# A change to a kernel

A Trainium2 kernel in Tile for eight cores. Each change is traced through the code before it is run; then its result is given, and at the end why.

## The inputs

From the reference program:

~~~python
D_MODEL = 1024
BATCH = 1
SEQ = 1024
DEPTH = 2
D_MIX = 1024
W_GRP = D_MIX // 4
HEAD_DIM = 64
N_HEADS = W_GRP // HEAD_DIM
NSA_DK = 64
CMP_STRIDE = 16
CMP_BLOCK = 2 * CMP_STRIDE
CMP_HIDDEN = 128
SEL_BLOCK = 64
N_SEL = 16
WINDOW = 512
Q_BLOCK = 128
REL_BUCKETS = 32
REL_MAX_EXACT = REL_BUCKETS // 2
REL_MAX_DIST = 128
SGU_CHUNK = 128
CONV_WIDTH = 31
RWKV_LORA = 32
RWKV_GN_EPS = 64e-5
RWKV_SHIFT_W = 3 * W_GRP + 2 * RWKV_LORA
PLE_DIM = 256
NORM_EPS = 1e-6
NEG = -1e30
FORCE = 1e4
PROJ_WIDTHS = [
    W_GRP, NSA_DK, NSA_DK, NSA_DK, NSA_DK, NSA_DK, NSA_DK, 3 * N_HEADS, W_GRP,
    W_GRP, W_GRP, W_GRP,
    W_GRP, W_GRP, W_GRP,
    RWKV_SHIFT_W, W_GRP,
]
N_IN = sum(PROJ_WIDTHS)
kernel_name = "hybrid_nsa_gmlp_conformer_rwkv7_block"
_drawn_inputs = setup_float32
def setup_float32(seed: int = 0) -> dict:
    key = jax.random.key(0)
    ks = iter(jax.random.split(key, 40))
    nrm = lambda shape, s=1.0: s * jax.random.normal(next(ks), shape, jnp.float32)
    D, L, C, H = DEPTH, RWKV_LORA, W_GRP, N_HEADS
    return {
        "x": nrm((BATCH, SEQ, D_MODEL)),
        "p": nrm((DEPTH, BATCH, SEQ, PLE_DIM)),
        "rel_bias": nrm((REL_BUCKETS, N_HEADS), 0.5),
        "w_in": nrm((D, D_MODEL, N_IN), D_MODEL ** -0.5),
        "w_out": nrm((D, D_MIX, D_MODEL), D_MIX ** -0.5),
        "g_pre": 1.0 + nrm((D, D_MODEL), 0.05),
        "g_post": 1.0 + nrm((D, D_MODEL), 0.05),
        "nsa_pos": nrm((D, 2, CMP_BLOCK, NSA_DK), 0.1),
        "nsa_w1": nrm((D, 2, CMP_BLOCK * NSA_DK, CMP_HIDDEN), (CMP_BLOCK * NSA_DK) ** -0.5),
        "nsa_w2": nrm((D, 2, CMP_HIDDEN, NSA_DK), CMP_HIDDEN ** -0.5),
        "sgu_ln_g": 1.0 + nrm((D, C), 0.05),
        "sgu_ln_b": nrm((D, C), 0.02),
        "sgu_w": nrm((D, H, SGU_CHUNK, SGU_CHUNK), SGU_CHUNK ** -0.5),
        "sgu_b": 1.0 + nrm((D, H, SGU_CHUNK), 0.05),
        "conv_w": nrm((D, CONV_WIDTH, C), CONV_WIDTH ** -0.5),
        "conv_b": nrm((D, C), 0.02),
        "conv_ln_g": 1.0 + nrm((D, C), 0.05),
        "conv_ln_b": nrm((D, C), 0.02),
        "conv_pw": nrm((D, C, C), C ** -0.5),
        "conv_pw_b": nrm((D, C), 0.02),
        "rwkv_mu": jax.random.uniform(next(ks), (D, RWKV_SHIFT_W), jnp.float32),
        "rwkv_w0": -2.0 + nrm((D, C), 1.0),
        "rwkv_w_up": nrm((D, L, C), 0.5 * L ** -0.5),
        "rwkv_a0": nrm((D, C), 0.1),
        "rwkv_a_up": nrm((D, L, C), 0.5 * L ** -0.5),
        "rwkv_k_k": 0.85 + nrm((D, C), 0.05),
        "rwkv_k_a": 1.0 + nrm((D, C), 0.05),
        "rwkv_r_k": nrm((D, H, HEAD_DIM), 0.1),
        "rwkv_gn_g": 1.0 + nrm((D, C), 0.05),
        "rwkv_gn_b": nrm((D, C), 0.02),
        "ple_proj": nrm((D, PLE_DIM, D_MODEL), PLE_DIM ** -0.5),
        "ple_gate": nrm((D, D_MODEL, D_MODEL), D_MODEL ** -0.5),
    }
def setup_float32(seed=0):
    import zlib
    import numpy as np
    out = dict(_drawn_inputs(seed))
    spreads = {}
    factors = {'nsa_pos': 3.336,
     'sgu_ln_g': 3.616,
     'sgu_ln_b': 8.0,
     'conv_b': 3.284,
     'conv_ln_b': 6.59,
     'conv_pw_b': 4.051,
     'rwkv_k_k': 3.085,
     'rwkv_gn_b': 4.047}
    for name, (base, spread) in spreads.items():
        noise = np.random.default_rng([zlib.crc32(name.encode()), seed]).standard_normal(out[name].shape)
        drawn = base * np.exp(spread * noise) if base else spread * noise
        out[name] = __import__('jax').numpy.asarray(drawn.astype(out[name].dtype))
    for name, factor in factors.items():
        out[name] = (out[name] * factor).astype(out[name].dtype)
    return out
def setup_inputs():
    return {k: jnp.asarray(v).astype(jnp.bfloat16) for k, v in setup_float32(0).items()}
~~~

## The kernel

This version passes the check below. Parts that the changes do not touch are left out, as marked.

~~~python
import math
import numpy as np
import ml_dtypes
import concourse.bass as bass
import concourse.tile as tile
from concourse import mybir
from concourse.kernels.custom_comms.mesh import tile_mesh_allgather_device
F32 = mybir.dt.float32
BF = mybir.dt.bfloat16
ACT = mybir.ActivationFunctionType
ALU = mybir.AluOpType
AX = mybir.AxisListType
GROUPS = [list(range(8))]
NEG = -1e30
NC = 8
SHIFT = 1040
VL = 2176
E05 = math.exp(-0.5)
GC = math.sqrt(2.0 / math.pi)
def input_shard_spec():
    a = ("core_a", "core_b", "hbm")
    return {"x": (None, a, None), "p": (None, None, a, None)}
def _bucket(n):
    n = np.maximum(n, 0)
    nf = np.maximum(n, 16).astype(np.float32)
    large = 16 + (np.log(nf / np.float32(16)) / np.float32(math.log(8.0)) * np.float32(16)).astype(np.int32)
    large = np.minimum(large, 31)
    return np.where(n < 16, n, large)
# ... lines 29 to 51 left out
def kernel(tc, ins, outs):
# ... lines 53 to 69 left out
    vec_d = nc.dram_tensor("vec_d", [4, VL], BF)
    from contextlib import ExitStack
    with ExitStack() as es:
        cp = es.enter_context(tc.tile_pool(name="cp", bufs=1))
        wp = es.enter_context(tc.tile_pool(name="wp", bufs=1))
        sp = es.enter_context(tc.tile_pool(name="sp", bufs=1))
        pr_ = es.enter_context(tc.tile_pool(name="pr", bufs=3, space=bass.MemoryType.PSUM))
        pa_ = es.enter_context(tc.tile_pool(name="pa", bufs=1, space=bass.MemoryType.PSUM))
        po = es.enter_context(tc.tile_pool(name="po", bufs=1, space=bass.MemoryType.PSUM))
        pb_ = es.enter_context(tc.tile_pool(name="pb", bufs=1, space=bass.MemoryType.PSUM))
        pw_ = es.enter_context(tc.tile_pool(name="pw", bufs=1, space=bass.MemoryType.PSUM))
        def mr_(shape=(128, 512), dt=F32, name="mr"):
            return alloc(pr_, shape, dt, "r", name, 3)
        aflip = [0]
        def mm(shape=(128, 512), dt=F32, name="mm"):
            aflip[0] ^= 1
            return (ma if aflip[0] else mc)(shape, dt, name)
        def ma(shape=(128, 512), dt=F32, name="mm"):
            return alloc(pa_, shape, dt, "a", name, 1)
        def mc(shape=(128, 512), dt=F32, name="mm"):
            return alloc(pa_, shape, dt, "c", name, 1)
        def mo(shape=(128, 512), dt=F32, name="mo"):
            return alloc(po, shape, dt, "po", name, 1)
        wb = [0]
        F2S = []
        def mw(shape=(128, 512), dt=F32, name="mw"):
            wb[0] = 1
            return alloc(pw_, shape, dt, "w", name, 1)
        def mb(shape=(128, 512), dt=F32, name="mb"):
            return alloc(pb_, shape, dt, "b", name, 1)
        ALIAS = {"x1": "every2", "xin": "mix", "tz": "NMQ", "rk": "sq", "DT": "sq", "x1T": "hT", "ysq": "sq", "bon": "lw", "every0": "every2", "mT": "hd", "hal": "kk0", "tc_": "cvt0", "pph": "TT", "zs": "TT", "zm": "NMQ", "swT": "sw", "k1": "Kt"}
        def t_(shape, dt, name):
            return alloc(sp, shape, dt, ALIAS.get(name, name), name, 1)
        HOP = {"PE": 0.18, "DVE": 0.13, "ACT": 0.13, "POOL": 0.13, "SP": 1.0, "CC": 0.3}
# ... lines 104 to 109 left out
        def alloc(pool, shape, dt, tag, name, bufs):
            t = pool.tile(list(shape), dt, tag=tag, name=name) if bufs == 1 else pool.tile(list(shape), dt, tag=tag, bufs=bufs, name=name)
            key = t[:].name
            hist = slots.setdefault(tag, [])
            if len(hist) >= bufs:
                old = hist[-bufs]
                e = max(wr.get(old, (0.0, ""))[0], rd.get(old, 0.0)) + 0.15
                wr[key] = (e, "")
            hist.append(key)
            return t
        def is_ap(x):
            return hasattr(x, "space") and hasattr(x, "name") and hasattr(x, "free_size")
        class Op:
            def __init__(self, eng, name, fn, a, k, pin=True):
                self.t0 = None
                self.eng, self.opname, self.fn, self.a, self.k, self.pin = eng, name, fn, a, k, pin
                aps = [x for x in list(a) + [v for n, v in k.items() if n not in ("accum_out", "out")] if is_ap(x)]
                outs_ = [k[n] for n in ("out", "accum_out") if n in k and is_ap(k[n])]
                if "out" not in k and aps:
                    outs_.append(aps[0])
                    aps = aps[1:]
                self.w, self.r = outs_, aps
                self.wn = [x.name for x in outs_]
                self.rn = [x.name for x in aps]
                self.dur = self.cost()
            def as_(self, t, suffix):
                self.wn = [n + suffix if n == t[:].name else n for n in self.wn]
                return self
# ... lines 138 to 173 left out
            def start(self):
                return max(free[self.eng], self.ready())
# ... lines 176 to 200 left out
            def emit(self):
                r = self.fn(*self.a, **self.k)
                if self.pin:
                    tc.keep_in_program_order(r)
                if self.eng == "POOL":
                    lastpool[0] = r.ins
        class Gather(Op):
            def __init__(self, out_, in_, stream=None):
                self.t0 = None
                self.eng, self.o, self.i, self.stream = "POOL", out_, in_, stream
                self.wn, self.rn = [out_.name], [in_.name]
                self.dur = 0.1
            def commit(self, s):
                free["POOL"] = s + 0.1
                rd[self.i.name] = max(rd.get(self.i.name, 0.0), s + 1.0)
                nb = 2.0
                for d in self.o.shape:
                    nb *= d
                b = max(dmaq[0], s + 0.6)
                dmaq[0] = b + nb / 360e3
                wr[self.o.name] = (dmaq[0] + 1.3, "CC")
            def emit(self):
                with tc.issue_after(lastpool[0]):
                    tile_mesh_allgather_device(tc, self.o, self.i, "R p f -> S p R f", replica_groups=GROUPS, stream=self.stream)
        def gather(o, i, stream=None):
            return Gather(o, i, stream)
        class need:
            def __init__(self, L, f):
                self.L, self.f = L, f
            def ok(self):
                return any(g in self.L.done for g in self.f.split("|"))
        class Pin:
            def __init__(self, eng, name):
                self._e, self._n = eng, name
            def __getattr__(self, n):
                f = getattr(self._e, n)
                return lambda *a, **k: Op(self._n, n, f, a, k)
        V, S, G, T, Q = Pin(nc.vector, "DVE"), Pin(nc.scalar, "ACT"), Pin(nc.gpsimd, "POOL"), Pin(nc.tensor, "PE"), Pin(nc.sync, "SP")
        dma = Q.dma_start
        def rsqrt(out_, in_, n):
            yield G.tensor_tensor(out_, in_, mhalf[:, 0:n], ALU.pow)
        x_sb = sp.tile([128, 1024], F32, name="x_sb")
        xin = t_([128, 1024], BF, "xin")
        CB = cp.tile([128, cb.shape[1]], BF, name="CB")
        CBa = cp.tile([128, 384], BF, name="CBa")
        smalls = [cp.tile([12, 128], BF, name=f"small{i}") for i in range(2)]
        tapsm = [cp.tile([64, 128], BF, name=f"tapsm{i}") for i in range(2)]
        IDb = CBa[:, 0:128]
        ANTI = CBa[:, 128:256]
        M_LT, M_LE = CB[:, 0:128], CB[:, 128:256]
        LEV = [CB[:, 640 + 128 * j: 768 + 128 * j] for j in range(7)]
        LEVT = [CB[:, 512:640]]
        rb = cp.tile([33, 4], BF, name="rb")
        ones = cp.tile([128, 128], BF, name="ones")
        mhalf = cp.tile([128, 8], F32, name="mhalf")
        every1 = cp.tile([128, 16, 514], BF, name="every1")
        Sall = cp.tile([128, 8, 2, 64], BF, name="Sall")
        cat = cp.tile([65, 128], BF, name="cat")
        pay = cp.tile([128, 514], BF, name="pay")
        pay2 = cp.tile([128, 384], BF, name="pay2")
        S0 = cp.tile([128, 2, 128], BF, name="S0")
        hid = cp.tile([128, 2, 64], BF, name="hid")
        vc = cp.tile([64, 65], BF, name="vc")
        kcT = cp.tile([97, 64], BF, name="kcT")
        qS = cp.tile([97, 4, 128], BF, name="qS")
        qW = cp.tile([97, 4, 128], BF, name="qW")
        wkS = cp.tile([97, 8, 128], BF, name="wkS")
        wkW = cp.tile([97, 5, 128], BF, name="wkW")
        zE = cp.tile([128, 7, 128], BF, name="zE")
        everyZ = cp.tile([128, 9, 7], BF, name="everyZ")
        zl = cp.tile([128, 7], BF, name="zl")
        halfid = cp.tile([128, 64], BF, name="halfid")
        SM = [cp.tile([128, 12], F32, name=f"sm{i}") for i in range(2)]
        SMB = [cp.tile([128, 64], BF, name=f"smb{i}") for i in range(2)]
        CF = cp.tile([128, cf.shape[1]], F32, name="CF")
        C_EX, C_IN, C_SU, W2 = CF[:, 0:128], CF[:, 128:256], CF[:, 256:384], CF[:, 384:386]
        WMK = CB[:, 1536:1664]
        SHM = CBa[:, 256:384]
        hkR = cp.tile([128, 4, 2, 128], BF, name="hkR")
        hkc_ = cp.tile([64, 4, 128], BF, name="hkc")
        oh_s = wp.tile([33, VL], BF, tag="Wg", name="oh_s")
        vec_s = wp.tile([4, VL], BF, tag="Wp", name="vec_s")
        ROWSA = [("rwkv_mu", 832), ("rwkv_k_k", 256), ("rwkv_k_a", 256)]
        ROWSB = [("rwkv_r_k", 256), ("rwkv_gn_g", 256), ("rwkv_gn_b", 256), ("sgu_ln_g", 256), ("sgu_ln_b", 256),
                 ("conv_ln_g", 256), ("conv_ln_b", 256), ("g_post", 1024)]
        PIECES = (("WR", 0, 2444, 3276), ("WA", 0, 0, 908), ("Wo", 512, 3276, 3532), ("Wo", 0, 1676, 2188),
# ... lines 287 to 289 left out
        LY = [Layer(), Layer()]
# ... lines 291 to 294 left out
        def walloc(L, i, t):
            w = {"WR": 832, "WA": 908, "Wo": 1024, "Wg": 1024}[t]
            if t == "WR":
                big = alloc(wp, [128, 6656], BF, "WR", f"WR{i}", 1)
                L.wt[t] = big[:, 0:8 * 832].rearrange("p (k c) -> p k c", k=8)
            else:
                L.wt[t] = alloc(wp, [128, 8, w], BF, t, f"{t}w{i}", 1)[:]
        def loadw(i, n, step=1):
            L = LY[i]
            t, o, a, b = PIECES[n]
            wsrc = ins["w_in"][i].rearrange("(k p) n -> p k n", p=128)
            for k0 in range(0, 8, step):
                yield dma(L.wt[t][:, k0:k0 + step, o:o + b - a], wsrc[:, k0:k0 + step, a:b])
        def loadrows(i, spec, tag):
            L = LY[i]
            tot = sum(w for _, w in spec)
            rows = alloc(wp, [128, tot], BF, tag, f"{tag}{i}", 1)
            c0 = 0
            for nm, w in spec:
                L.P[nm] = rows[:, c0:c0 + w]
                c0 += w
                a = ins[nm][i]
                src = a.rearrange("a b -> (a b)") if len(a.shape) == 2 else a
                yield dma(L.P[nm], src.unsqueeze(0).to_broadcast([128, src.shape[0]]))
        def load_lora(i):
            lo = alloc(wp, [65, 512], BF, "lora", f"lora{i}", 1)
            yield G.memset(lo[:], 0.0)
            yield dma(lo[0:32, 0:256], ins["rwkv_w_up"][i, :, :])
            yield dma(lo[32:64, 256:512], ins["rwkv_a_up"][i, :, :])
            yield dma(lo[64:65, 0:256], ins["rwkv_w0"][i, :].unsqueeze(0))
            yield dma(lo[64:65, 256:512], ins["rwkv_a0"][i, :].unsqueeze(0))
            LY[i].lo = lo
        def load_w1(i):
            L = LY[i]
            L.w1 = alloc(wp, [128, 32, 128], BF, "w1", f"w1_{i}", 1)
            for a in range(2):
                for q in range(0, 32, 8):
                    yield dma(L.w1[64 * a:64 * a + 64, q:q + 8, :], ins["nsa_w1"][i, a].rearrange("(q d) n -> d q n", d=64)[:, q:q + 8, :])
            L.w2t = cp.tile([128, 2, 64], BF, name=f"w2_{i}")
            yield dma(L.w2t[:], ins["nsa_w2"][i].rearrange("a p d -> p a d"))
            L.pos = t_([64, 64], BF, "pos")
            yield dma(L.pos[:], ins["nsa_pos"][i].rearrange("a q d -> (a q) d"))
        def load_misc(i):
            L = LY[i]
# ... lines 339 to 351 left out
        def load_out(i, which):
            L = LY[i]
            tag, nm = (("Wo", "w_out"), ("Wg", "ple_gate"))[which]
            t = alloc(wp, [128, 8, 1024], BF, tag, f"{nm}{i}", 1)
            for k in range(8):
                yield dma(t[:, k, :], ins[nm][i].rearrange("(k p) n -> p k n", p=128)[:, k, :])
            if which:
                L.Wgt = t
            else:
                L.Wout = t
        def Wc(L, k, c0, c1):
            for (t, o, a, b) in PIECES:
                if a <= c0 and c1 <= b:
                    return L.wt[t][:, k, c0 - a + o:c1 - a + o]
            raise ValueError(c0)
        def proj(L, c0, w, lhs, p_, col=0):
            for k in range(8):
                yield T.matmul(p_[:, col:col + w], lhs(k), Wc(L, k, c0, c0 + w), start=k == 0, stop=k == 7)
            return p_
        def mkgate(L, j, src):
            tt = t_([128, 256], F32, f"gtmp{int(j > 0)}")
            yield S.activation(tt[:], src, ACT.Tanh, scale=0.5)
            yield V.scalar_tensor_tensor(L.gate[:, j, :], tt[:], 1.0, src, ALU.add, ALU.mult)
        def Rgen(i):
            L = LY[i]
            P = L.P
# ... lines 378 to 380 left out
            for n in range(2):
                yield S.activation(mr_()[:], x_sb[:, 512 * n:512 * n + 512], ACT.Square, scale=1.0 / 32, accum_out=ss[:, n:n + 1])
            ms = t_([128, 1], F32, "ms")
            rs = t_([128, 1], F32, "rs")
# ... lines 385 to 393 left out
            for n in range(2):
# ... lines 395 to 397 left out
                else:
                    yield S.activation(h[:, cs], x_sb[:, cs], ACT.Copy, scale=rs[:])
            for n in range(2):
                pt = mr_((128, 4, 128), BF)
# ... lines 402 to 405 left out
                else:
                    for k in range(4, 8):
                        yield S.activation(hT[:, k, 32:160], pt[:, k - 4, :], ACT.Copy, scale=SM[i][:, k:k + 1])
            L.done.add("hT0")
            hal = t_([128, 8, 32], BF, "hal")
            yield V.tensor_copy(hal[:], hT[:, :, 128:160])
            yield gather(every0[:, 1:9].rearrange("p r k t -> p r (k t)"), hal[:].rearrange("p k t -> p (k t)"))
            yield need(LY[0], "ms")
            L.gate = t_([128, 4, 256], BF, "gate")
            L.mix = t_([128, 1024], BF, "mix")
            L.done.add("hT")
            L.done.add("ex0")
            own = lambda k: hT[:, k, 32:160]
            yield need(L, "ld_WR")
            yield need(L, "ld_rowsA")
            zA, zB = mr_(), mr_()
            yield from proj(L, 2444 + 768, 64, own, zA, 0)
            yield from proj(L, 2444 + 256, 512, own, zB, 0)
            yield from proj(L, 2444, 256, own, zA, 64)
            zs = t_([128, 832], BF, "zs")
            zm = t_([128, 832], BF, "zm")
# ... lines 427 to 463 left out
            for b in (0, 1):
                yield T.matmul(xr[:, 128 * b:128 * b + 128], zE[:, b, :], IDb, start=False, stop=b == 1, skip_group_check=True)
            yield S.activation(cat[0:32, :], plor[0:32, :], ACT.Tanh)
            yield S.copy(cat[32:64, :], plor[32:64, :])
            r_, k_, v_ = xs[:, 0:256], xs[:, 256:512], xs[:, 512:768]
# ... lines 469 to 472 left out
            tz = t_([128, 512], F32, "tz")
            yield S.activation(tz[:, 0:256], pl[:, 0:256], ACT.Tanh, scale=0.5)
            yield S.activation(tz[:, 256:512], pl[:, 256:512], ACT.Tanh, scale=0.5)
            sq = t_([128, 256], F32, "sq")
            yield S.activation(sq[:], kk0[:], ACT.Square)
            yield S.copy(xs[:, 256:768], xk[:])
            yield S.copy(xs[:, 0:256], xr[:, 0:256])
# ... lines 480 to 503 left out
            exn = t_([128, 256], BF, "exn")
            yield S.activation(exn[:], pe[:, 256:512], ACT.Exp, scale=-1.0)
            kk = t_([128, 4, 64], BF, "kk")
            yield V.tensor_tensor(kk[:], kk0[:].rearrange("p (h d) -> p h d", h=4), rn[:].unsqueeze(2).to_broadcast([128, 4, 64]), ALU.mult)
# ... lines 508 to 518 left out
            TT = t_([128, 2, 4, 128], BF, "TT")
# ... lines 520 to 525 left out
            XX, LT = [], []
# ... lines 527 to 550 left out
            NMQ = t_([128, 4, 3, 128], BF, "NMQ")
            MV = t_([128, 4, 64], BF, "MV")
# ... lines 553 to 556 left out
            DT = t_([128, 2, 128], F32, "DT")
            def nmq(hh):
                j, s = hh // 2, hh % 2
                sl = slice(64 * s, 64 * s + 64)
                p_ = mr_((128, 3, 128))
                yield T.matmul(p_[:, 0, :], TT[sl, j, 2, :], TT[sl, j, 1, :], start=True, stop=True)
                yield T.matmul(p_[:, 1:3, :], TT[sl, j, 3, :], TT[sl, j, 0:2, :], start=True, stop=True)
                yield V.tensor_tensor(NMQ[:, hh].rearrange("p a b -> p (a b)"), p_[:].rearrange("p a b -> p (a b)"), CB[:, 128:512], ALU.mult)
# ... lines 565 to 625 left out
            GH = t_([128, 2, 2, 2, 64], BF, "GH")
# ... lines 627 to 677 left out
            ysq = t_([128, 256], F32, "ysq")
            yield S.activation(ysq[:], py[:].rearrange("p h d -> p (h d)"), ACT.Square)
            ve = t_([128, 4], F32, "gve")
            yield V.tensor_reduce(ve[:], ysq[:].rearrange("p (h d) -> p h d", h=4), AX.X, ALU.add)
# ... lines 682 to 698 left out
            for n in range(2):
                cs = slice(512 * n, 512 * n + 512)
                yield S.activation(junk[:, cs], os_[n][:], ACT.Square, scale=1.0 / 32, accum_out=s2[:, n:n + 1])
                if n == 1:
                    yield V.scalar_tensor_tensor(ms[:], s2[:, 0:1], 1e-6, s2[:, 1:2], ALU.add, ALU.add)
# ... lines 704 to 729 left out
            for n in range(2):
                cs = slice(512 * n, 512 * n + 512)
                p_ = pgs[n]
                yield S.activation(th[:, cs], p_[:], ACT.Tanh, scale=0.5)
                yield V.tensor_tensor(th[:, cs], th[:, cs], L.pph[:, cs], ALU.mult)
                if i == 0:
# ... lines 736 to 744 left out
        def bonus(i):
            L = LY[i]
# ... lines 747 to 760 left out
            yield G.tensor_tensor(bon[:], bon[:], P["rwkv_gn_b"], ALU.add)
            yield G.tensor_tensor(bon[:], bon[:], L.gate[:, 3, :], ALU.mult)
            L.gg = t_([128, 256], BF, "gg")
            yield G.tensor_tensor(L.gg[:], P["rwkv_gn_g"], L.gate[:, 3, :], ALU.mult)
            L.done.add("bon")
        def lnorm(L, dst, src, gk, bk, eps, nm):
            st = t_([128, 6], F32, nm + "st")
            yield V.bn_stats(st[:], src)
            ag = t_([128, 2], F32, nm + "ag")
            yield V.bn_aggr(ag[:], st[:])
            ve = t_([128, 1], F32, nm + "ve")
            yield V.tensor_scalar(ve[:], ag[:, 1:2], eps, None, ALU.add)
            rv = t_([128, 1], F32, nm + "rv")
            yield from rsqrt(rv[:], ve[:], 1)
            t0 = t_([128, 256], BF, nm + "t0")
            yield V.tensor_scalar(t0[:], src, ag[:, 0:1], rv[:], ALU.subtract, ALU.mult)
            yield V.tensor_tensor(t0[:], t0[:], L.P[gk], ALU.mult)
            yield V.tensor_tensor(dst, t0[:], L.P[bk], ALU.add)
        def F1gen(i):
            L = LY[i]
            P = L.P
            yield need(L, "hT")
            hT = L.hT
            own = lambda k: hT[:, k, 32:160]
            yield need(L, "ld_WA")
            WA = L.wt["WA"]
            pk = mm((128, 384))
            for (c0, w, col) in ((256, 128, 0), (384, 64, 128), (512, 64, 256)):
                for k in range(8):
                    yield T.matmul(pk[0:w, col:col + 128], WA[:, k, c0:c0 + w], own(k), start=k == 0, stop=k == 7)
            yield S.copy(pay[:, 0:128], pk[:, 0:128])
            yield S.copy(pay[0:64, 128:384], pk[0:64, 128:384])
            pv = yield from proj(L, 448, 460, own, mm())
            yield S.copy(pay[:, 384:448], pv[:, 0:64])
            yield S.copy(pay[:, 449:513], pv[:, 128:192])
            yield gather(every1[:, 7:15, :], pay[:], stream="kv")
            L.done.add("kv")
            thg = t_([128, 12], F32, "thg")
            yield S.activation(thg[:], pv[:, 192:204], ACT.Tanh, scale=0.5)
            gts = t_([128, 4, 3], F32, "gts")
            yield from mkgate(L, 0, pv[:, 204:460])
            yield V.tensor_scalar(gts[:].rearrange("p h b -> p (h b)"), thg[:], 1.0, 0.5, ALU.add, ALU.mult)
            pq = mm((64, 4, 128))
            for hh in range(4):
                for k in range(8):
                    yield T.matmul(pq[:, hh, :], WA[:, k, 64 * hh:64 * hh + 64], own(k), start=k == 0, stop=k == 7)
            yield S.mul(qS[0:64], pq[:], 0.125)
            yield V.tensor_copy(qW[0:64], qS[0:64])
# ... lines 809 to 814 left out
            def neg_rows(mx, q):
                nm = t_([128, 4], BF, "nm" + sfx)
                yield V.tensor_scalar(nm[:], mx, -1e29, -1.0, ALU.max, ALU.mult)
                pr = mk((97, 4, 128))
                for hh in range(4):
                    yield T.matmul(pr[96:97, hh, :], nm[:, hh:hh + 1], IDb, start=True, stop=True)
                yield S.copy(q[96:97].rearrange("p a b -> p (a b)"), pr[96:97].rearrange("p a b -> p (a b)"))
            def finish(po_, br, dst):
                den = t_([128, 4], F32, "den" + sfx)
                yield V.tensor_scalar(den[:], po_[:, :, 64], 1e-30, None, ALU.max)
                yield V.reciprocal(den[:], den[:])
                yield V.tensor_tensor(den[:], den[:], gts[:, :, br], ALU.mult)
                yield V.tensor_tensor(dst, po_[:, :, 0:64], den[:].unsqueeze(2).to_broadcast([128, 4, 64]), ALU.mult)
            def hk(hs, j):
                a = hkR[:, hs, j, :]
                return a.rearrange("p a b -> p (a b)") if hs.stop - hs.start == 1 else a
# ... lines 831 to 847 left out
                def pv_(pT, m):
                    for hh in range(4):
                        yield T.matmul(pob[:, hh, :], pT[:, hh, :], vchunk(m), start=(m == 0 and hh == 0),
                                 stop=(m == nch - 1 and hh == 3), skip_group_check=True)
# ... lines 852 to 865 left out
                yield from pv_(*prev)
                if hook is not None:
                    yield from hook()
                yield from finish(pob, br, dst)
            return neg_rows, finish, smax, sexp
        def SELgen(i):
            L = LY[i]
            yield need(L, "F1a")
            neg_rows, finish, smax, sexp = attn_tools(L, ma, "s")
            yield V.tensor_copy(wkS[0:64], every1[0:64, bass.ds(pid, 8), 128:256])
            wvS = t_([128, 8, 65], BF, "wvS")
            yield G.tensor_copy(wvS[:], every1[:, bass.ds(pid, 8), 384:449])
            yield need(LY[0], "hk0")
            mx8 = t_([128, 4, 2], F32, "mx8")
            mx = t_([128, 4], F32, "mx")
            yield from smax(qS, wkS, 8, [((hh,), half, 4 * half, 4 * half + 4) for hh in range(4) for half in range(2)], mx8)
            yield V.tensor_reduce(mx[:], mx8[:], AX.X, ALU.max)
            yield from neg_rows(mx[:], qS)
            L.ys = t_([128, 4, 64], F32, "yt")
            yield from sexp(1, qS, wkS, lambda m: wvS[:, m, :], 8, mo((128, 4, 65)), L.ys[:], [ma])
            L.done.add("sel")
        def CWgen(i):
            L = LY[i]
            yield need(L, "F1a")
            neg_rows, finish, smax, sexp = attn_tools(L, mc, "c")
            yield need(L, "ld_w1")
            pos = L.pos
            pt = mc((128, 64), BF)
            yield T.transpose(pt[0:64, 0:64], pos[:, :], CBa[0:64, 0:64])
            yield S.copy(every1[0:64, 15, 0:32], pt[0:64, 0:32])
            pt2 = mc((128, 64))
            yield T.matmul(pt2[64:128, 0:32], pos[:, :], CBa[0:64, 32:64], start=True, stop=True)
            yield S.copy(every1[64:128, 15, 0:32], pt2[64:128, 0:32])
            hz = t_([128, 2, 64], F32, "hz")
            hth = t_([128, 2, 64], F32, "hth")
            posb = t_([128, 2], F32, "posb")
            w1, w2t = L.w1, L.w2t
            for a in range(2):
                sl = slice(64 * a, 64 * a + 64)
                ph = mc((128, 2, 72))
                kv = every1[sl, 7:16, 0:128].rearrange("p r (n q) -> p r n q", q=16)
                for part in range(2):
                    for q in range(16):
                        yield T.matmul(ph[:, part], w1[sl, 16 * part + q, :], kv[:, :, :, q], start=q == 0, stop=q == 15)
                yield V.tensor_copy(posb[:, a:a + 1], ph[:, 0, 64:65])
                yield V.tensor_tensor(posb[:, a:a + 1], posb[:, a:a + 1], ph[:, 1, 65:66], ALU.add)
                yield V.tensor_scalar(hz[:, a, 0:63], ph[:, 0, 0:63], posb[:, a:a + 1], None, ALU.add)
                yield V.tensor_tensor(hz[:, a, 0:63], hz[:, a, 0:63], ph[:, 1, 1:64], ALU.add)
                yield S.activation(hth[:, a, 0:63], hz[:, a, 0:63], ACT.Tanh, scale=0.5)
                yield V.scalar_tensor_tensor(hid[:, a, 0:63], hth[:, a, 0:63], 1.0, hz[:, a, 0:63], ALU.add, ALU.mult)
            yield S.copy(wkW[0:64], every1[0:64, 3:16][:, bass.ds(pid, 5), 256:384])
            wv = t_([128, 5, 65], BF, "wv")
            yield G.tensor_copy(wv[:], every1[:, 3:16][:, bass.ds(pid, 5), 449:514])
            pkc = mc((128, 128))
            yield T.matmul(pkc[0:64, 0:64], w2t[:, 0, :], hid[:, 0, :], start=True, stop=True)
            yield T.matmul(pkc[0:64, 64:128], hid[:, 1, :], w2t[:, 1, :], start=True, stop=True)
            yield S.mul(kcT[0:64, :], pkc[0:64, 0:64], 0.5)
            yield S.mul(vc[:, 0:64], pkc[0:64, 64:128], 0.5)
            L.done.add("hid")
            yield need(LY[0], "hk0")
            J64 = CBa[0:64, 192:256]
            hkc = hkc_
            pm = mc((128, 4, 64))
            for hh in range(4):
                yield T.matmul(pm[:, hh, :], qS[0:64, hh, :], kcT[0:64, :], start=True, stop=False)
                yield T.matmul(pm[:, hh, :], hkc[:, hh, :], J64, start=False, stop=True)
            mxc = t_([128, 4], F32, "mxc")
            yield V.tensor_reduce(mxc[:], pm[:], AX.X, ALU.max)
            yield from neg_rows(mxc[:], qW)
            pc = mc((128, 512))
            yield T.matmul(pc[0:64, :], J64, hkc[:].rearrange("p h t -> p (h t)"), start=True, stop=False)
            yield T.matmul(pc[0:64, :], kcT[:], qW[:].rearrange("p h t -> p (h t)"), start=False, stop=True)
            ptc = t_([64, 4, 128], BF, "ptc")
            yield S.activation(ptc[:].rearrange("p h t -> p (h t)"), pc[0:64, :], ACT.Exp)
            poc = mc((128, 4, 65))
            for hh in range(4):
                yield T.matmul(poc[:, hh, :], ptc[:, hh, :], vc[:], start=True, stop=True)
            ya = t_([128, 4, 64], F32, "ya")
            yw = t_([128, 4, 64], F32, "yw")
            yield from finish(poc, 0, ya[:])
            mxw = t_([128, 4, 2], F32, "mxw")
            mx = t_([128, 4], F32, "mxc")
            spw = [((hh,), 0, 1, 5) for hh in range(4)] + [((0, 1, 2, 3), 1, 0, 1)]
            yield from smax(qW, wkW, 5, spw, mxw)
            yield V.tensor_reduce(mx[:], mxw[:], AX.X, ALU.max)
            yield from neg_rows(mx[:], qW)
            fl = lambda t: t[:].rearrange("p h d -> p (h d)")
            def hook():
                if "sel" in L.done:
                    yield V.tensor_tensor(ya[:], ya[:], L.ys[:], ALU.add)
                    yield V.tensor_tensor(fl(ya), fl(ya), L.gate[:, 0, :], ALU.mult)
                    L.done.add("yag")
            yield need(L, "pyd")
            yield from sexp(2, qW, wkW, lambda m: wv[:, m, :], 5, mc((128, 4, 65)), yw[:], [mr_], hook)
            g0 = L.gate[:, 0, :]
            if "yag" in L.done:
                yield V.tensor_tensor(fl(yw), fl(yw), g0, ALU.mult)
                yield V.tensor_tensor(L.mix[:, 0:256], fl(yw), fl(ya), ALU.add)
            else:
                yield V.tensor_tensor(ya[:], ya[:], yw[:], ALU.add)
                yield need(L, "sel")
                yield V.tensor_tensor(ya[:], ya[:], L.ys[:], ALU.add)
                yield V.tensor_tensor(L.mix[:, 0:256], fl(ya), g0, ALU.mult)
            L.done.add("F1")
        def F2gen(i):
            L = LY[i]
            P = L.P
            yield need(L, "hT")
            hT = L.hT
            own = lambda k: hT[:, k, 32:160]
            yield need(L, "ld_Wo")
            pzd = yield from proj(L, 3276, 256, own, mb())
            yield from mkgate(L, 3, pzd[:, 0:256])
            L.done.add("zd")
            yield need(L, "halo")
            xc = t_([128, 2, 160], BF, "xc")
            for c in range(2):
                gl = mb((128, 2, 160))
                for n in range(2):
                    c0 = 1676 + 256 * n + 128 * c
                    for k in range(8):
                        yield T.matmul(gl[:, n, :], Wc(L, k, c0, c0 + 128), hT[:, k, :], start=k == 0, stop=k == 7)
                tt = t_([128, 160], F32, "ctmp")
                yield S.activation(tt[:], gl[:, 1, :], ACT.Tanh, scale=0.5)
                yield V.scalar_tensor_tensor(xc[:, c, :], tt[:], 1.0, gl[:, 0, :], ALU.add, ALU.mult)
            L.done.add("lo0")
            xc2 = t_([128, 2, 2, 160], BF, "xc2")
            yield V.memset(xc2[64:128, :, :, 159:160], 0.0)
            yield V.tensor_copy(xc2[0:64, :, 0, :], xc[0:64, :, :])
            yield V.tensor_copy(xc2[64:128, :, 1, 0:159], xc[64:128, :, 1:160])
            yield S.copy(xc2[64:128, :, 0, 0:159], xc[0:64, :, 1:160])
            yield S.copy(xc2[0:64, :, 1, :], xc[64:128, :, :])
            yield need(L, "dg")
            yield need(L, "ld_misc")
            dg = L.dg
            pcv = mb((128, 256))
            for c in range(2):
                cs = slice(128 * c, 128 * c + 128)
                yield T.matmul(pcv[:, cs], ones[0:1, :], P["conv_b"][:, cs], start=True, stop=False, skip_group_check=True)
                for g in (2 * c, 2 * c + 1):
                    for pair in range(16):
                        yield T.matmul(pcv[:, 64 * g:64 * g + 64], xc2[:, c, g % 2, 2 + 2 * pair:130 + 2 * pair], dg[:, g, pair, :],
                                       start=False, stop=pair == 15 and g % 2 == 1, skip_group_check=True)
            L.done.add("dgfree")
            yc = t_([128, 256], BF, "yc")
            yield from lnorm(L, yc[:], pcv[:, 0:256], "conv_ln_g", "conv_ln_b", 1e-5, "cv")
            L.done.add("pcv")
            F2S[1] = 0.0
            tc_ = t_([128, 256], BF, "tc_")
            yield S.activation(tc_[:], yc[:], ACT.Tanh, scale=0.5)
            yield V.scalar_tensor_tensor(yc[:], tc_[:], 1.0, yc[:], ALU.add, ALU.mult)
            yield need(L, "F2b")
            pt = mw((128, 2, 128), BF)
            for c in range(2):
                yield T.transpose(pt[:, c, :], yc[:, 128 * c:128 * c + 128], IDb)
            ycT = t_([128, 2, 128], BF, "ycT")
            yield S.mul(ycT[:], pt[:], 0.5)
            pw = mw((128, 256))
            yield T.matmul(pw[:], ones[0:1, :], P["conv_pw_b"], start=True, stop=False)
            for c in range(2):
                yield T.matmul(pw[:], ycT[:, c, :], L.cpw[:, c, :], start=False, stop=c == 1)
            yield need(L, "g2")
            yield V.tensor_tensor(L.mix[:, 512:768], pw[:], L.gate[:, 2, :], ALU.mult)
            wb[0] = 0
            L.done.add("F2")
            if i == 0:
                yield need(L, "ld_sm1")
                yield from smprep(1, mw)
                yield from tapprep(1, mw)
                L.done.add("sm1")
            F2S[1] = 0.3
            pt = mw((128, 2, 128), BF)
            for k in range(2):
                yield T.transpose(pt[:, k, :], L.pin[:, 128 * k:128 * k + 128], IDb)
            pT_ = t_([128, 2, 128], BF, "pT_")
            yield S.copy(pT_[:].rearrange("p a b -> p (a b)"), pt[:].rearrange("p a b -> p (a b)"))
            wb[0] = 0
            yield need(L, "F3")
            L.pph = t_([128, 1024], BF, "pph")
            for n in range(2):
                q_ = (ma, mc)[n]()
                for k in range(2):
                    yield T.matmul(q_[:], pT_[:, k, :], L.Wp[:, k, 512 * n:512 * n + 512], start=k == 0, stop=k == 1)
                yield S.mul(L.pph[:, 512 * n:512 * n + 512], q_[:], 0.5)
            L.done.add("pph")
        def F2bgen(i):
            L = LY[i]
            P = L.P
            yield need(L, "hT")
            yield need(L, "zd")
            hT = L.hT
            own = lambda k: hT[:, k, 32:160]
            yield need(L, "ld_misc")
            pt = mw((128, 4, 128), BF)
            for hh in range(4):
                yield T.transpose(pt[:, hh, :], L.sw[:, hh, :], IDb)
            swT = t_([128, 4, 128], BF, "swT")
            yield V.tensor_tensor(swT[:], pt[:], M_LE.unsqueeze(1).to_broadcast([128, 4, 128]), ALU.mult)
            wb[0] = 0
            yield need(L, "ld_Wg")
            pz = mw()
            yield from proj(L, 908, 256, own, pz, 0)
            yield from proj(L, 1164, 256, own, pz, 256)
            uvs = t_([128, 1024], F32, "tg")
            uvr, sqv = uvs[:, 0:512], uvs[:, 512:1024]
            yield S.activation(sqv, pz[:], ACT.Square)
            yield S.copy(uvr, pz[:])
            wb[0] = 0
            pg_ = mw()
            yield from proj(L, 1420, 256, own, pg_, 0)
            yield V.tensor_scalar(sqv, sqv, 0.044715, 1.0, ALU.mult, ALU.add)
            yield G.tensor_tensor(sqv, sqv, uvr, ALU.mult)
            yield from proj(L, 2188, 256, own, pg_, 256)
            yield S.activation(sqv, sqv, ACT.Tanh, scale=GC)
            uv = t_([128, 512], BF, "uv")
            yield V.scalar_tensor_tensor(uv[:], sqv, 1.0, uvr, ALU.add, ALU.mult)
            vn = t_([128, 256], BF, "vn")
            yield from lnorm(L, vn[:], uv[:, 256:512], "sgu_ln_g", "sgu_ln_b", 4e-5, "sg")
            yield from mkgate(L, 1, pg_[:, 0:256])
            yield from mkgate(L, 2, pg_[:, 256:512])
            wb[0] = 0
            L.done.add("g2")
            L.done.add("lo1")
            uvg = t_([128, 256], BF, "yb")
            yield G.tensor_tensor(uvg[:], uv[:, 0:256], L.gate[:, 1, :], ALU.mult)
            psv = mw((128, 256))
            for hh in range(4):
                yield T.matmul(psv[:, 64 * hh:64 * hh + 64], swT[:, hh, :], vn[:, 64 * hh:64 * hh + 64], start=True, stop=True)
            for hh in range(4):
                hs = slice(64 * hh, 64 * hh + 64)
                yield V.scalar_tensor_tensor(L.mix[:, 256 + 64 * hh:320 + 64 * hh], psv[:, hs], SM[i][:, 8 + hh:9 + hh], uvg[:, hs], ALU.add, ALU.mult)
            wb[0] = 0
            L.done.add("F2b")
        def F3gen(i):
            L = LY[i]
            yield need(L, "pcv")
            yield need(L, "F2b")
            yield need(L, "sel")
            yield need(L, "ld_out")
            L.os_ = [mo(), mb()]
            L.mT = t_([128, 8, 128], BF, "mT")
            rem = [("F2b", 2), ("mix", 6), ("F2", 4), ("F1", 0)]
            cnt = [0]
            def pick():
                return next((r for r in rem if r[0] in L.done), None)
            def trans(k0):
                pt = ma((128, 2, 128), BF)
                for n in range(2):
                    yield T.transpose(pt[:, n, :], L.mix[:, 128 * (k0 + n):128 * (k0 + n) + 128], IDb)
                yield S.mul(L.mT[:, k0:k0 + 2, :], pt[:], 0.25 if k0 == 2 else 0.5)
            def outp(k0):
                c = cnt[0]
                cnt[0] += 1
                for n in range(2):
                    for k in (k0, k0 + 1):
                        yield T.matmul(L.os_[n][:], L.mT[:, k, :], L.Wout[:, k, 512 * n:512 * n + 512], start=c == 0 and k == k0, stop=c == 3 and k > k0)
            prev = None
            while rem:
                r = pick()
                if r is None:
                    if prev is not None:
                        yield from outp(prev)
                        prev = None
                        if pick() is not None:
                            continue
                    yield need(L, "|".join(x[0] for x in rem))
                    r = pick()
                rem.remove(r)
                yield from trans(r[1])
                if prev is not None:
                    yield from outp(prev)
                prev = r[1]
            yield from outp(prev)
            L.done.add("F3")
        LY0 = LY[0]
        def smprep(i, mk=mb):
            pt = mk((128, 128), BF)
            yield T.transpose(pt[:, 0:12], smalls[i][:, :], CBa[0:12, 0:12])
            yield V.tensor_copy(SM[i][:], pt[:, 0:12])
        def tapprep(i, mk=mb):
            pt = mk((128, 128), BF)
            yield T.transpose(pt[:, 0:64], tapsm[i][:, :], CBa[0:64, 0:64])
            yield V.tensor_copy(SMB[i][:], pt[:, 0:64])
        def Pgen():
            for i in range(2):
                yield V.memset(tapsm[i][:], 0.0)
            yield V.memset(rb[:], NEG)
            LY0.done.add("rbms")
            yield V.memset(ones[:], 1.0)
            yield V.memset(mhalf[:], -0.5)
            yield V.tensor_copy(x_sb[:, 0:512], xin[:, 0:512])
            yield V.tensor_copy(x_sb[:, 512:1024], xin[:, 512:1024])
            LY0.done.add("x")
            yield from smprep(0)
            LY0.done.add("sm")
            yield V.tensor_tensor(halfid[:], IDb[:, 0:64], IDb[:, 64:128], ALU.add)
            yield V.tensor_scalar(halfid[:], halfid[:], 0.5, None, ALU.mult)
            yield need(LY0, "hT")
            for c0 in range(0, VL, 512):
                w = min(512, VL - c0)
                p_ = mb()
                yield T.matmul(p_[0:4, 0:w], rb[:, :], oh_s[:, c0:c0 + w], start=True, stop=True)
                yield S.copy(vec_s[:, c0:c0 + w], p_[0:4, 0:w])
            LY0.done.add("vec")
            yield from tapprep(0)
            LY0.done.add("smt")
        def PGgen():
            yield need(LY0, "rms")
            yield G.memset(zl[:], 0.0)
            yield G.memset(everyZ[:, 0, :], 0.0)
            yield V.memset(zE[:], 0.0)
            yield G.memset(cat[64:65, :], 1.0)
            yield G.memset(pay[:, 384:514], 1.0)
            yield G.memset(pay[64:128, 128:384], 0.0)
            yield need(LY0, "hT0")
            yield V.memset(every1[:, 0:7, :], 0.0)
            yield V.memset(every1[:, 15, :], 0.0)
            for t in (qS, qW):
                yield G.memset(t[64:96], 0.0)
            for t in (wkS, wkW):
                yield V.memset(t[64:96], 0.0)
            LY0.done.add("msq")
            yield G.memset(kcT[64:96], 0.0)
            yield G.memset(kcT[96:97, :], 1.0)
            for t in (wkS, wkW):
                yield V.memset(t[96:97], 1.0)
            yield G.memset(pay2[:], 0.0)
            yield G.memset(Sall[:, 0], 0.0)
            yield G.memset(S0[:], 0.0)
            yield G.memset(hid[:], 0.0)
            yield G.memset(vc[:], 1.0)
            LY0.done.add("ms")
        def DGgen(i):
            L = LY[i]
            if i == 0:
                yield need(L, "ms")
                yield need(L, "smt")
            else:
                yield need(LY0, "F2")
                yield need(LY0, "sm1")
            L.dg = alloc(wp, [128, 4, 16, 64], BF, "dg", "dg", 1)
            dg = L.dg
            for g in range(4):
                for t0 in range(0, 16, 4):
                    yield G.tensor_tensor(dg[:, g, t0:t0 + 4], halfid[:].unsqueeze(1).to_broadcast([128, 4, 64]),
                                          SMB[i][:, 16 * g + t0:4 + 16 * g + t0].unsqueeze(2).to_broadcast([128, 4, 64]), ALU.mult)
            L.done.add("dg")
        def Dgen():
            A, B = LY[0], LY[1]
            def smalls_(i):
                small = smalls[i]
                yield dma(small[0:8, :], ins["g_pre"][i, :].rearrange("(k p) -> k p", p=128))
                yield dma(small[8:12, :], ins["sgu_b"][i, :, :])
            def taps_(i):
                small = tapsm[i]
                for g in range(4):
                    w64 = ins["conv_w"][i, :, 64 * g:64 * g + 64]
                    yield dma(small[16 * g:15 + 16 * g, :].rearrange("p (a c) -> p a c", a=2), w64[0:30, :].rearrange("(p a) c -> p a c", a=2))
                    yield dma(small[15 + 16 * g:16 + 16 * g, 0:64], w64[30:31, :])
            def weave(big, small, n=1):
                small = list(small)
                for b in big:
                    yield b
                    for _ in range(n):
                        if small:
                            yield small.pop(0)
                yield from small
            for n in range(2):
                yield dma(xin[:, 512 * n:512 * n + 512], ins["x"][0, :, 512 * n:512 * n + 512])
            yield dma(CBa[:], cba_d[:, :])
            walloc(A, 0, "WR")
            yield need(A, "rbms")
            rbl = [dma(rb[0:32, :], ins["rel_bias"][:, :]), dma(oh_s[:], oh_d[:, :])]
            yield from weave(loadw(0, 0, 2), list(smalls_(0)) + list(loadrows(0, ROWSA, "rowsA")), 2)
            A.done.add("ld_WR")
            A.done.add("ld_rowsA")
            walloc(A, 0, "WA")
            yield from weave(loadw(0, 1, 2), rbl + list(load_lora(0)) + [dma(CF[:], cf_d[:, :])] + list(taps_(0)), 2)
            A.done.add("ld_WA")
            yield need(A, "zE")
            yield dma(CB[:], cb_d[:, :])
            yield need(A, "msq")
            def augs():
                for t in (qS, qW):
                    yield dma(t[65:66].rearrange("p a b -> p (a b)"), aug_d[9:10, 0:512])
                for t, n in ((wkS, 0), (wkW, 3)):
                    f = t[:].rearrange("p a b -> p (a b)")
                    yield dma(f[64:65], aug_d[8:9, 128 * n:])
                    yield dma(f[65:66], aug_d[bass.ds(pid, 1), 128 * n:])
            yield from weave(load_w1(0), augs())
            A.done.add("ld_w1")
            yield need(A, "vec")
            walloc(A, 0, "Wo")
            def vecs():
                yield dma(vec_d[:, :], vec_s[:])
                yield dma(hkR[:].rearrange("p h j t -> p h (j t)"), bass.AP(vec_d, SHIFT - 127, [[1, 128], [VL, 4], [1, 256]]))
                yield dma(hkc_[:], bass.AP(vec_d, pid * 128 + (SHIFT - 1039), [[16, 64], [VL, 4], [1, 128]]))
                for t in (qS, qW):
                    yield dma(t[64:65], bass.AP(vec_d, SHIFT + 512, [[1, 1], [VL, 4], [1, 128]]))
            yield from weave(loadw(0, 2, 2), vecs(), 2)
            A.done.add("hk0")
            yield from loadw(0, 3, 2)
            A.done.add("ld_Wo")
            walloc(A, 0, "Wg")
            yield from loadw(0, 4, 2)
            yield from loadw(0, 5, 2)
            A.done.add("ld_Wg")
            yield from load_misc(0)
            A.done.add("ld_misc")
            yield from smalls_(1)
            yield from taps_(1)
            A.done.add("ld_sm1")
            yield need(A, "WAfree")
            walloc(B, 1, "WA")
            yield from loadw(1, 1)
            B.done.add("ld_WA")
            yield need(A, "L")
            yield from load_lora(1)
            yield from loadrows(1, ROWSA, "rowsA")
            B.done.add("ld_rowsA")
            yield need(A, "lo0")
# ... lines 1287 to 1317 left out
        def chain(*gs):
            for g in gs:
                yield from g
        def SELall():
            for i in range(2):
                yield from SELgen(i)
        def CWall():
            for i in range(2):
                yield from CWgen(i)
        def F1all():
            for i in range(2):
                yield need(LY[i], "hT")
                yield from F1gen(i)
        def F2all():
            for i in range(2):
                yield need(LY[i], "hT")
                yield from F2gen(i)
        def F2ball():
            for i in range(2):
                yield from F2bgen(i)
        def Rall():
            for i in range(2):
                yield from Rgen(i)
# ... lines 1341 to 1346 left out
        def fetch(n):
            try:
                pend[n] = next(streams[n][0])
            except StopIteration:
                alive[n], pend[n] = False, None
        hist = []
        def warm(g, st_):
            if wb[0]:
                return
            while hist and hist[0][0] < st_ - 3.4:
# ... lines 1357 to 1365 left out
        AGE = 0.15
# ... lines 1367 to 1395 left out
~~~

## The check

Each version is built for the chip and then run in the instruction-level simulator with its race detector on. The run must end, and the outputs must be finite and agree with the reference within bounds. A version can fail by a data race, a semaphore race, a deadlock, NaN or inf, wrong values, a read of memory that it has not written, or a refusal by the build. The simulator fills memory that was never written with NaN and refuses most reads of bytes that still belong to an earlier tile. Tile gives a tile its slot at its first write; tiles of one tag take their slots in the order in which the code first writes them, while other ready work may be reordered; a deadlock over slots is found when the kernel is built.

## Change 1, to the kernel above

~~~diff
--- before.py
+++ after.py
@@ -1063,27 +1063,27 @@
             yield V.tensor_tensor(swT[:], pt[:], M_LE.unsqueeze(1).to_broadcast([128, 4, 128]), ALU.mult)
             wb[0] = 0
             yield need(L, "ld_Wg")
+            pg_ = mw()
+            yield from proj(L, 1420, 256, own, pg_, 0)
+            yield from proj(L, 2188, 256, own, pg_, 256)
+            gt = t_([128, 512], F32, "gtmp2")
+            yield S.activation(gt[:], pg_[:], ACT.Tanh, scale=0.5)
+            yield V.scalar_tensor_tensor(L.gate[:, 1:3, :].rearrange("p a b -> p (a b)"), gt[:], 1.0, pg_[:], ALU.add, ALU.mult)
+            wb[0] = 0
             pz = mw()
             yield from proj(L, 908, 256, own, pz, 0)
             yield from proj(L, 1164, 256, own, pz, 256)
             uvs = t_([128, 1024], F32, "tg")
             uvr, sqv = uvs[:, 0:512], uvs[:, 512:1024]
-            yield S.activation(sqv, pz[:], ACT.Square)
+            yield S.activation(sqv, pz[:], ACT.Square, scale=math.sqrt(0.044715))
             yield S.copy(uvr, pz[:])
             wb[0] = 0
-            pg_ = mw()
-            yield from proj(L, 1420, 256, own, pg_, 0)
-            yield V.tensor_scalar(sqv, sqv, 0.044715, 1.0, ALU.mult, ALU.add)
-            yield G.tensor_tensor(sqv, sqv, uvr, ALU.mult)
-            yield from proj(L, 2188, 256, own, pg_, 256)
+            yield G.scalar_tensor_tensor(sqv, sqv, 1.0, uvr, ALU.add, ALU.mult)
             yield S.activation(sqv, sqv, ACT.Tanh, scale=GC)
             uv = t_([128, 512], BF, "uv")
             yield V.scalar_tensor_tensor(uv[:], sqv, 1.0, uvr, ALU.add, ALU.mult)
             vn = t_([128, 256], BF, "vn")
             yield from lnorm(L, vn[:], uv[:, 256:512], "sgu_ln_g", "sgu_ln_b", 4e-5, "sg")
-            yield from mkgate(L, 1, pg_[:, 0:256])
-            yield from mkgate(L, 2, pg_[:, 256:512])
-            wb[0] = 0
             L.done.add("g2")
             L.done.add("lo1")
             uvg = t_([128, 256], BF, "yb")
~~~

### Trace

1. The hunk in F2bgen:
 - `pg_ = mw()` with both its projections moves ahead of `pz`: PSUM tag "w", one buffer.
 - New `gt`, [128,512] F32, tag "gtmp2", in pool sp.
 - One Tanh and one V op fill `L.gate[:, 1:3, :]`, replacing `mkgate` for 1 and 2.
 - Square gains `scale=math.sqrt(0.044715)`.
 - V.tensor_scalar and G.tensor_tensor on `sqv` become one `G.scalar_tensor_tensor`.
 - The late `mkgate` pair and its `wb[0] = 0` go.

2. Does the moved `pg_` read weights that have not landed? Columns 1420..1676 and 2188..2444 are projected after `yield need(L, "ld_Wg")`, as `pz` is. Part of PIECES is left out, but the same `proj` calls with the same arguments stood after that same need before. "lo1" is still marked done after all four projections, so no reload is released early.

3. Does the one "w" slot cycle? The order is swT's `pt` (read by V), `pg_` (read by S.activation, then V), `pz` (read by Square and copy), and `psv`. Each tile's last reader is yielded before the next tile's first matmul. PE's wait for the slot therefore points at ops already emitted, and no cycle arises. F2gen takes "w" only after `need(L, "F2b")`. Layer 1's F2bgen waits for "zd" of layer 1, which F2all reaches only after F2gen(0) has ended.

4. Can `warm` take the slot mid-use? Between the gate write and `pz = mw()` there is no yield, so `wb[0]` goes 0 then 1 unseen. After `S.copy(uvr, pz[:])` it stays 0 until `psv = mw((128, 256))`, a longer window than before. No live PSUM tile remains in it: `pg_` and `pz` have had their last reads emitted. The body of `warm` is partly left out; the window holds nothing of F2bgen's for it to damage.

5. Is the gate arithmetic the same? For j=1, columns 0:256 of `pg_` feed gate 1; for j=2, columns 256:512 feed gate 2. `L.gate[:, 1:3, :]` is [128,2,256], contiguous, and flattens to 512 in that order. The value is (tanh(src/2)+1)*src, as `mkgate` wrote. The V op has `gt` in SBUF and `pg_` in PSUM: one PSUM tensor input, within the limit that the Trainium skill's PSUM page gives. Output is bf16 in SBUF.

6. Is the GELU argument the same? Square gives (sqrt(0.044715)·x)² = 0.044715x². The next op gives (0.044715x²+1)·x; with GC on the Tanh this equals the old result. At x=2: 0.17886, then 2.35772, both ways. No factor is lost.

7. Who orders `sqv`? Square writes it, G reads and writes it in place, S reads it for Tanh, all through the tile `uvs`; Tile adds the waits between engines. The Pool op reads the same elements that it writes, so no core reads another core's partitions.

8. Space: "gtmp2" adds 512·4 = 2048 bytes per partition. "gtmp1" remains for `mkgate(L, 3, ...)`, so nothing is saved. Many sp tiles are in lines left out, so the total cannot be formed.

9. Is `G.scalar_tensor_tensor` legal on Pool? Operands: `sqv` and `uvr`, both F32 SBUF halves of `uvs`, immediate 1.0, all on partitions 0..127. Memory is right, and PSUM is not touched. The instruction itself is another matter. Every printed Pool compute op is memset, tensor_copy or tensor_tensor. `rsqrt` even raises to a constant power through `G.tensor_tensor(out_, in_, mhalf[:, 0:n], ALU.pow)`, keeping a [128,8] tile of -0.5 for what an immediate form would do. The old lines left `sqv*0.044715+1` to V and gave Pool only the product. The Trainium skill's GPSIMD page names tensor_tensor, memset, tensor_copy and iota there; its vector page treats scalar_tensor_tensor as a Vector instruction. Neither states a refusal, so this stays open, with the code's shape pointing towards one.

10. Other readers: "g2" is marked after both gate halves are emitted; `uvg` and mix 512:768 read them later, with tile deps. Layer 1's gate, one slot, is first written after layer 0's readers. Nothing fails there.

11. Weighing: values, slots, order and wake-ups all hold. The riskiest new access is the fused scalar op on Pool, for which no printed line gives a precedent and around which `mhalf` appears to work; 2 KiB more of SBUF is a smaller risk of the same kind. Either would be met at the build, before any run. The forecast is a refusal by the build, moderately held; if the instruction is accepted and the space suffices, the version should pass.

Verdict before the run: the build refuses it (chance of passing: 40 in 100).

### Result

The version was refused by the build.

~~~text
ValueError: I-1474: Engine Pool is invalid for TensorScalarPtr instruction. Must be DVE. A scalar_tensor_tensor runs only on the Vector engine (DVE), and the compiler refuses the program. Use nc.vector.scalar_tensor_tensor
~~~

## Trying a fix

Step 9 of the trace left this fault open and leaned towards it. The message's Engine Pool and TensorScalarPtr belong to `yield G.scalar_tensor_tensor(sqv, sqv, 1.0, uvr, ALU.add, ALU.mult)`, the one such call issued through G in the printed lines. The message allows only DVE, so the same fused call has to go out through V.

~~~diff
--- before.py
+++ after.py
@@ -1079,5 +1079,5 @@
             yield S.copy(uvr, pz[:])
             wb[0] = 0
-            yield G.scalar_tensor_tensor(sqv, sqv, 1.0, uvr, ALU.add, ALU.mult)
+            yield V.scalar_tensor_tensor(sqv, sqv, 1.0, uvr, ALU.add, ALU.mult)
             yield S.activation(sqv, sqv, ACT.Tanh, scale=GC)
             uv = t_([128, 512], BF, "uv")
~~~

The V form has the operands and operators of the later printed `V.scalar_tensor_tensor(uv[:], sqv, 1.0, uvr, ALU.add, ALU.mult)`, so the build should accept it. Both inputs start at partition 0, and Tile orders the in-place use. The remaining risk is the 2048 bytes per partition of "gtmp2", whose pool total rests partly on left-out lines, and the changed emission order. Those weigh less than the cured refusal. Chance of passing: 77 in 100.

The patched version passed the check.

The run confirms that the fused call is accepted on V and that the rest of change 1, the moved `pg_`, `gt` with its 2048 bytes and the scaled Square, passes with it; the patched version was not run on a chip. The patch cures the fault and adds no order. It gives up Pool's share of this step, which now falls to V. The patched call shares only its inputs and operators with the later call on `uv[:]`: it writes `sqv` in place, in F32, where that call writes a bf16 tile.

## Why change 1 failed

The deciding rule comes from the message: a scalar_tensor_tensor runs on the Vector engine alone. Operands play no part, since `sqv` and `uvr` lie in SBUF, which Pool may use. Before the change the lines kept to the rule: the multiply by a constant and the add of 1.0 were done on V, and Pool was given a plain `tensor_tensor`.

On a chip. The build refuses this version, so no program exists and nothing reaches a chip.

The trace in hindsight. The forecast was right. Step 9 decided it: it singled out the fused call on Pool, inferred the refusal from the shape of the code and left it "open"; the message supplies the rule.

Step 9's "Every printed Pool compute op is memset, tensor_copy or tensor_tensor" speaks of the kernel before the change, where it holds.

The values 0.17886 and 2.35772 at x=2 and the 2048 bytes of `gt` recount correctly. Step 4 rested partly on the omitted body of `warm`, and step 8 on omitted tiles. The patched version keeps `gt` and the longer window, so both doubts are settled for the check.

To carry over. When a fusion moves an operation to another engine, check that the fused instruction itself exists on that engine, apart from whether its operands are legal there.
